# A change to a kernel

A Trainium2 kernel in Tile for eight cores. Each change is traced through the code before it is run; then its result is given, and at the end why.

## The inputs

From the reference program:

~~~python
D_MODEL = 2048
BATCH = 1
SEQ = 512
DEPTH = 1
N_MIXERS = 4
HEAD_DIM = 128
N_HEADS = D_MODEL // HEAD_DIM
D_FF = 4 * D_MODEL
EPS = 1e-6
NEG = -1e30
BIG = 1e4
CONV_WIDTH = 3
NSA_KV_GROUPS = 4
NSA_HPG = N_HEADS // NSA_KV_GROUPS
CMP_LEN = 32
CMP_STRIDE = 16
SEL_LEN = 64
SEL_TOPK = 16
WINDOW = 512
Q_BLOCK = 128
SEL_Q_CHUNK = 64
POOL_WINDOWS = (2, 4, 8, 16)
POOL_GROUP = D_MODEL // len(POOL_WINDOWS)
NSA_IN_WIDTH = N_HEADS * HEAD_DIM + 6 * NSA_KV_GROUPS * HEAD_DIM + 3 * N_HEADS
kernel_name = 'hybrid_interleaved_conv_nsa_pool_stickbreak'
_drawn_inputs = setup_float32
def setup_float32(seed: int = 0) -> dict:
    key = jax.random.key(0)
    ks = iter(jax.random.split(key, 32))
    f32 = jnp.float32
    D, dh, L = D_MODEL, HEAD_DIM, CMP_LEN
    nA, nB, nC, nD = (_n_layers_of(kd) for kd in range(N_MIXERS))
    def nrm(shape, fan_in, mult=1.0):
        return jax.random.normal(next(ks), shape, f32) * (mult * fan_in ** -0.5)
    def gain(shape):
        return 1.0 + 0.05 * jax.random.normal(next(ks), shape, f32)
    return {
        'x': jax.random.normal(next(ks), (BATCH, SEQ, D), f32),
        'mix_norm': gain((DEPTH, D)),
        'mlp_norm': gain((DEPTH, D)),
        'mlp_w1': nrm((DEPTH, D, D_FF), D),
        'mlp_w2': nrm((DEPTH, D_FF, D), D_FF),
        'conv_w_in': nrm((nA, D, 3 * D), D),
        'conv_w': nrm((nA, CONV_WIDTH, D), CONV_WIDTH),
        'conv_w_out': nrm((nA, D, D), D),
        'nsa_w_in': nrm((nB, D, NSA_IN_WIDTH), D),
        'nsa_q_gain': gain((nB, dh)),
        'nsa_k_gain': gain((nB, 3, dh)),
        'nsa_cmp_pos': 0.5 * jax.random.normal(next(ks), (nB, 2, L, dh), f32),
        'nsa_cmp_w1': nrm((nB, 2, L * dh, dh), L * dh),
        'nsa_cmp_w2': nrm((nB, 2, dh, dh), dh),
        'nsa_w_out': nrm((nB, N_HEADS * dh, D), N_HEADS * dh),
        'pool_w': nrm((nC, len(POOL_WINDOWS), POOL_GROUP, POOL_GROUP), POOL_GROUP),
        'pool_scale': gain((nC, D)),
        'sb_w_in': nrm((nD, D, 3 * N_HEADS * dh), D),
        'sb_q_gain': gain((nD, dh)),
        'sb_k_gain': gain((nD, dh)),
        'sb_w_out': nrm((nD, N_HEADS * dh, D), N_HEADS * dh),
    }
def setup_float32(seed=0):
    import zlib
    import numpy as np
    out = dict(_drawn_inputs(seed))
    spreads = {}
    factors = {}
    for name, (base, spread) in spreads.items():
        noise = np.random.default_rng([zlib.crc32(name.encode()), seed]).standard_normal(out[name].shape)
        drawn = base * np.exp(spread * noise) if base else spread * noise
        out[name] = jnp.asarray(drawn.astype(out[name].dtype))
    for name, factor in factors.items():
        out[name] = (out[name] * factor).astype(out[name].dtype)
    return out
def setup_inputs():
    return {k: jnp.asarray(v).astype(jnp.bfloat16) for k, v in setup_float32(0).items()}
~~~

## The kernel

This version passes the check below.

~~~python
from concourse import bass, mybir
from concourse.masks import make_identity
D, S, NCORE, FF = 2048, 512, 8, 8192
CH = D // NCORE
FC = FF // NCORE
KT = D // 128
H = S // 2
EPS = 1e-6
BF, F32 = mybir.dt.bfloat16, mybir.dt.float32
ALU = mybir.AluOpType
ACTF = mybir.ActivationFunctionType
ENG = mybir.EngineType
EVENS_ODDS = list(range(0, KT, 2)) + list(range(1, KT, 2))
CORES = ("core_a", "core_b", "hbm")
GROUPS = [list(range(8))]
def input_shard_spec():
    return {
        "conv_w_out": (None, None, CORES),
        "mlp_w1": (None, None, CORES),
        "mlp_w2": (None, None, CORES),
    }
def kernel(tc, ins, outs):
    nc = tc.nc
    out = outs[0]
    x = ins["x"][0]
    w_in = ins["conv_w_in"][0].rearrange("(k p) (j c) -> p k j c", p=128, j=3)
    w_out = ins["conv_w_out"][0].rearrange("(k p) c -> p k c", p=128)
    w1 = ins["mlp_w1"][0].rearrange("(k p) c -> p k c", p=128)
    w2 = ins["mlp_w2"][0].rearrange("(r f p) c -> p r f c", p=128, r=8)
    with (
        tc.tile_pool(name="const", bufs=1) as const,
        tc.tile_pool(name="wts", bufs=1) as wts,
        tc.tile_pool(name="act", bufs=1) as act,
        tc.tile_pool(name="big", bufs=8) as big,
        tc.tile_pool(name="mid", bufs=4) as mid,
        tc.tile_pool(name="tmp", bufs=2) as tmp,
        tc.tile_pool(name="ps", bufs=1, space=bass.MemoryType.PSUM) as ps,
        tc.manual_schedule(engines={ENG.PE, ENG.SP, ENG.Activation, ENG.DVE}),
    ):
        def bank(i, dt=F32):
            return ps.tile([128, 512 if dt == F32 else 1024], dt, tag=f"b{i}", name=f"b{i}")
        count = [0]
        def gather(dst, src):
            dst = dst[:]
            count[0] += 1
            with tc.collective(replica_groups=GROUPS, shared_outs=[dst], sems=1, stream=f"s{count[0] % 4}") as cc:
                (recv,) = cc.sems
                inc = cc.remote_dma_broadcast_einops(dst, src, remote_sem=recv, repeat="R p f -> S p R f")
                cc.wait_inc(recv, inc, acquire=[dst])
        local = [list(range(4)), list(range(2))]
        xr = [act.tile([128, 2, len(local[h]) * 128], BF, tag=f"s{2 - h}", name=f"xr{h}") for h in range(2)]
        xo = act.tile([128, 4, CH], BF, name="xo")
        grow = const.tile([KT, 128], BF, name="grow")
        rows = const.tile([4, 2 * 128], BF, name="rows")
        junk = const.tile([128, 512], BF, name="junk")
        nc.vector.memset(junk[:], 0.0)
        warm = const.tile([128, 2], F32, name="warm")
        nc.vector.memset(warm[:], 1.0)
        ident = const.tile([128, 128], BF, name="ident")
        make_identity(nc, ident[:])
        ones = const.tile([128, 1], BF, name="ones")
        nc.gpsimd.memset(ones[:], 1.0)
        xc = x.rearrange("(c p) d -> p c d", p=128)
        gain_rows = ins["mix_norm"][0].rearrange("(k p) -> k p", p=128)
        order = local[0] + [k for k in EVENS_ODDS if k not in local[0]]
        win = [big.tile([128, 4, 3, CH], BF, tag="big", name=f"win{g}") for g in range(4)]
        def wk(k, j, m):
            i = order.index(k)
            return win[i // 4][:, i % 4, j, m * 128 : (m + 1) * 128]
        def paced(dst, src, after):
            d = nc.sync.dma_start(dst, src)
            if after is not None:
                tc.add_manual_dep(d.ins, after.ins.name, mybir.DependencyInfo(mybir.DependencyClass.Sync, mybir.DependencyReason.DATA), reason="pace loads")
        def load_win(i, after=None, n=2):
            for i in range(i, i + n):
                paced(win[i // 4][:, i % 4], w_in[:, order[i], :, own], after)
        nc.scalar.dma_start(xr[0][:], xc[:, 0:2, 0 : len(local[0]) * 128])
        nc.scalar.dma_start(grow[:], gain_rows)
        nc.scalar.sqrt(warm[:], warm[:])
        pid = nc.sync.partition_id()
        own = bass.ds(pid * CH, CH)
        load_win(0, n=1)
        nc.sync.dma_start(xo[:, 0:2, :], xc[:, 0:2, own])
        load_win(1)
        nc.sync.dma_start(xr[1][:], xc[:, 2:4, 0 : len(local[1]) * 128])
        load_win(3)
        wo = wts.tile([128, KT, CH], BF, name="wo")
        w1s = wts.tile([128, KT, FC], BF, name="w1s")
        w2s = wts.tile([128, 8, 8, CH], BF, name="w2s")
        loads1 = [(w1s[:, k : k + 4, q : q + 256], w1[:, k : k + 4, q : q + 256]) for q in range(0, FC, 256) for k in range(0, KT, 4)]
        loads2 = loads1[12:] + [(w2s[:, f // 2, r : r + 4, :], w2[:, r : r + 4, f // 2, :]) for f in range(0, 16, 2) for r in (0, 4)]
        wps = bank(0)
        for _ in range(6):
            nc.tensor.matmul(wps[:], junk[:, 0:128], junk[:], start=True, stop=True)
        gains = const.tile([128, KT], F32, name="gains")
        pid_v = nc.vector.partition_id()
        own_gain = [gains[:, bass.ds(pid_v * 2 + m, 1)] for m in range(2)]
        vec = const.tile([128, 8], F32, name="vec")
        xL = [act.tile([128, len(local[h]), H], BF, tag=f"s{3 + h}", name=f"xL{h}") for h in range(2)]
        xT0 = [mid.tile([128, 8, H], BF, tag="mid", name=f"xT0{m}") for m in range(2)]
        xT1 = big.tile([128, KT, H], BF, tag="big", name="xT1")
        xT1v = xT1[:].rearrange("p (r m) t -> p r m t", r=8)
        xoT = act.tile([128, 2, 2, H], BF, name="xoT")
        xsh = act.tile([128, 2, 2, H], BF, tag="s0", name="xsh")
        rb = const.tile([128, S], F32, name="rb")
        rb2 = const.tile([128, S], F32, name="rb2")
        def rowcols(i, dst, src, n, times=1):
            vps = bank(i, BF)
            for m in range(times):
                nc.tensor.transpose(vps[:, m * n : (m + 1) * n], src[:, m * 128 : (m + 1) * 128], ident[0:n, 0:n])
            nc.vector.tensor_copy(dst[:, 0 : n * times], vps[:, 0 : n * times])
        def own_transposed(tps, h, m):
            for c in range(2):
                nc.tensor.transpose(tps[:, (2 * m + c) * 128 : (2 * m + c + 1) * 128], xo[:, 2 * h + c, m * 128 : (m + 1) * 128], ident[:])
        def own_evac(tps, h, m):
            ev = nc.vector.tensor_scalar(xsh[:, h, m, :], tps[:, m * H : (m + 1) * H], own_gain[m], None, ALU.mult)
            nc.scalar.copy(xoT[:, h, m, :], tps[:, m * H : (m + 1) * H])
            return ev
        rowcols(5, gains, grow, KT)
        def local_transposed(tps, src, ks):
            for i, k in enumerate(ks):
                for c in range(2):
                    nc.tensor.transpose(tps[:, (2 * i + c) * 128 : (2 * i + c + 1) * 128], src[:, c, k * 128 : (k + 1) * 128], ident[:])
        def local_evac(tps, h, ks):
            for i, k in enumerate(ks):
                piece = tps[:, i * H : (i + 1) * H]
                if k % 2 == 0:
                    nc.vector.tensor_scalar(xL[h][:, k, :], piece, gains[:, k : k + 1], None, ALU.mult)
                else:
                    nc.scalar.mul(xL[h][:, k, :], piece, gains[:, k : k + 1])
        pieces = [(6, local[0][0:1]), (7, local[0][1:2]), (3, local[0][2:])]
        tpl = [bank(i, BF) for i, ks in pieces]
        for tps, (_, ks) in zip(tpl, pieces):
            local_transposed(tps, xr[0], ks)
            local_evac(tps, 0, ks)
        own_act = bass.ds(nc.scalar.partition_id() * CH, CH)
        def xT(k):
            return xL[0][:, k, :] if k in local[0] else xT0[k % 2][:, k // 2, :]
        def shared_stats(sumsq, tag):
            st = const.tile([128, 8], BF, name=f"st{tag}")
            nc.vector.tensor_copy(st[:, 0:4], sumsq[:])
            nc.vector.tensor_tensor(st[:, 4:8], sumsq[:], st[:, 0:4], ALU.subtract)
            SS = const.tile([128, 8, 8], BF, name=f"SS{tag}")
            gather(SS, st[:])
            return SS
        def mean_eps(SS, tag):
            r = const.tile([128, 4], F32, name=f"r{tag}")
            nc.vector.tensor_reduce(r[:], SS[:].rearrange("p r (h c) -> p c r h", h=2), mybir.AxisListType.XY, ALU.add)
            nc.vector.tensor_scalar(r[:], r[:], 1.0 / D, EPS, ALU.mult, ALU.add)
            return r
        def share_sumsq():
            ss = const.tile([128, 4], F32, name="ss")
            for c in range(4):
                scr = tmp.tile([128, CH], BF, tag="scr", name="scr")
                nc.scalar.activation(scr[:], xo[:, c, :], ACTF.Square, accum_out=ss[:, c : c + 1])
            return shared_stats(ss, "x")
        def rstds(SSx):
            rstd = mean_eps(SSx, "x")
            nc.vector.reciprocal(rstd[:], rstd[:])
            nc.scalar.sqrt(rstd[:], rstd[:])
            hl = const.tile([128, 2, 4], BF, name="hl")
            nc.vector.tensor_copy(hl[:, 0, :], rstd[:])
            nc.vector.tensor_tensor(hl[:, 1, :], rstd[:], hl[:, 0, :], ALU.subtract)
            return hl
        def rstds_by_row(hl):
            rps = bank(7)
            for c in range(4):
                for i in range(2):
                    nc.tensor.matmul(rps[:, c * 128 : (c + 1) * 128], hl[:, i, c : c + 1].to_broadcast([128, 128]), ident[:], start=i == 0, stop=i == 1)
            nc.scalar.copy(rb[:], rps[:])
            for h in range(2):
                nc.vector.tensor_tensor(rb2[:, h * H : (h + 1) * H], rb[:, h * H : (h + 1) * H], rb[:, h * H : (h + 1) * H], ALU.mult)
        tap = lambda t, m: vec[:, 4 * m + t : 4 * m + t + 1]
        ysh = act.tile([128, 2, 2, H], BF, tag="s1", name="ysh")
        u = [act.tile([128, S + 2], F32, name=f"u{m}") for m in range(2)]
        for m in range(2):
            nc.vector.memset(u[m][:, 0:2], 0.0)
        Y = [[None, None], [None, None]]
        def conv(h, parts):
            a, b = h * H, (h + 1) * H
            ys = [tmp.tile([128, H], F32, name="y", tag="y") for _ in parts]
            now = lambda m: u[m][:, 2 + a : 2 + b]
            for m, pc, pv in parts:
                nc.vector.tensor_tensor(now(m), pc, rb2[:, a:b], ALU.mult)
            for m, pc, pv in parts:
                nc.vector.tensor_tensor(now(m), now(m), pv, ALU.mult)
            for (m, pc, pv), y in zip(parts, ys):
                nc.vector.tensor_scalar(y[:], now(m), tap(2, m), None, ALU.mult)
            for t in (1, 0):
                for (m, pc, pv), y in zip(parts, ys):
                    nc.vector.scalar_tensor_tensor(y[:], u[m][:, t + a : t + b], tap(t, m), y[:], ALU.mult, ALU.add)
            for y in ys:
                nc.vector.tensor_tensor(y[:], y[:], rb[:, a:b], ALU.mult)
            return ys
        def gate(h, m, y, pb):
            nc.vector.tensor_tensor(ysh[:, h, m, :], y[:], pb, ALU.mult)
            Y[h][m] = mid.tile([128, 8, H], BF, tag="mid", name=f"Y{h}{m}")
            gather(Y[h][m], ysh[:, h, m, :])
        accs = [[], []]
        def acc(h, m, j):
            if h == 1 and j == 0:
                return accs[1][2 + m][:, 0:H]
            return accs[h][2][:, m * H : (m + 1) * H] if j == 0 else accs[h][m][:, (j - 1) * H : j * H]
        def contract(h, k, src, first, last, groups):
            for m, j in groups:
                mm = nc.tensor.matmul(acc(h, m, j), wk(k, j, m), src, start=first and (j == 1 or (j == 0 and (m == 0 or h == 1))), stop=last and (j == 2 or (j == 0 and (m == 1 or h == 1))))
            return mm
        def share_own(m):
            tpo = bank(7 - m, BF)
            own_transposed(tpo, 0, m)
            ev = own_evac(tpo, 0, m)
            gather(xT0[m], xsh[:, 0, m, :])
            return ev
        groups = [(0, 1), (0, 2), (0, 0), (1, 1), (1, 2), (1, 0)]
        accs[0] = [bank(i) for i in range(3)]
        for i, k in enumerate(order):
            mm = contract(0, k, xT(k), i == 0, i == KT - 1, groups)
            if i == 0:
                ev = share_own(0)
                load_win(5, ev)
            if i == len(local[0]) - 2:
                tpl = bank(6, BF)
                local_transposed(tpl, xr[1], local[1])
                local_evac(tpl, 1, local[1])
            if i == len(local[0]) - 1:
                load_win(7, ev, n=3)
                accs[1] = [bank(i) for i in range(3, 6)]
                for k1 in local[1]:
                    mm = contract(1, k1, xL[1][:, k1, :], k1 == 0, False, groups[:5])
                    if k1 == 1:
                        ev = share_own(1)
                nc.sync.dma_start(xo[:, 2:4, :], xc[:, 2:4, own])
                load_win(10, ev)
                nc.scalar.dma_start(rows[0:3, :], ins["conv_w"][0, :, own_act])
                nc.scalar.dma_start(rows[3:4, :], ins["mlp_norm"][0:1, own_act])
                SSx = share_sumsq()
            if i == 4:
                load_win(12, mm)
            if i == 6:
                load_win(14, mm)
            if i == 10:
                tpo = bank(7, BF)
                for m in range(2):
                    own_transposed(tpo, 1, m)
                for m in range(2):
                    nc.vector.tensor_scalar(xsh[:, 1, m, :], tpo[:, m * H : (m + 1) * H], own_gain[m], None, ALU.mult)
                    gather(xT1v[:, :, m, :], xsh[:, 1, m, :])
                nc.scalar.copy(xoT[:, 1].rearrange("p m t -> p (m t)"), tpo[:, 0 : 2 * H])
                rowcols(6, vec, rows, 4, 2)
                hl = rstds(SSx)
            if 10 <= i < 14:
                q = slice(4 * i - 40, 4 * i - 36)
                paced(wo[:, q, :], w_out[:, q, :], mm)
        rstds_by_row(hl)
        ys = conv(0, [(m, acc(0, m, 1), acc(0, m, 2)) for m in range(2)])
        for m in range(2):
            gate(0, m, ys[m], acc(0, m, 0))
        n = 0
        rest = [k for k in EVENS_ODDS if k not in local[1]]
        for m, j in ((0, 1), (0, 2), (1, 1), (1, 2), (0, 0), (1, 0)):
            if (m, j) == (1, 0):
                accs[1].append(bank(2))
                rest += local[1]
            for i, k in enumerate(rest):
                mm = contract(1, k, xL[1][:, k, :] if k in local[1] else xT1[:, k, :], i == 0 and len(rest) == KT, i == len(rest) - 1, [(m, j)])
                if i % 7 == 6 and n < 10:
                    paced(*loads1[n], mm)
                    n += 1
            if j == 2:
                Y[1][m] = conv(1, [(m, acc(1, m, 1), acc(1, m, 2))])[0]
            if j == 0:
                gate(1, m, Y[1][m], acc(1, m, 0))
        x1T = act.tile([128, 2, S], BF, tag="s3", name="x1T")
        zsh = act.tile([128, 2, 2, H], BF, tag="s0", name="zsh")
        sq1 = act.tile([128, 2, 2, H], BF, tag="s2", name="sq1")
        Z = [[None, None], [None, None]]
        for h in range(2):
            for m in range(2):
                p = bank((6, 7, 0, 1)[2 * h + m])
                for mk in range(2):
                    for r in range(8):
                        mm = nc.tensor.matmul(p[:, 0:H], wo[:, 2 * r + mk, m * 128 : (m + 1) * 128], Y[h][mk][:, r, :], start=mk == 0 and r == 0, stop=mk == 1 and r == 7)
                    if h == 0 and n < 12:
                        paced(*loads1[n], mm)
                        n += 1
                t = tmp.tile([128, H], F32, name="t", tag="y")
                nc.vector.tensor_tensor(t[:], p[:, 0:H], xoT[:, h, m, :], ALU.add)
                nc.vector.tensor_scalar(zsh[:, h, m, :], t[:], vec[:, 4 * m + 3 : 4 * m + 4], None, ALU.mult)
                Z[h][m] = act.tile([128, 8, H], BF, name=f"Z{h}{m}")
                gather(Z[h][m], zsh[:, h, m, :])
                nc.scalar.copy(x1T[:, m, h * H : (h + 1) * H], t[:])
                nc.scalar.activation(sq1[:, h, m, :], t[:], ACTF.Square)
        def stats1():
            ssp = bank(4)
            for c in range(4):
                for m in range(2):
                    nc.tensor.matmul(ssp[:, c : c + 1], sq1[:, c // 2, m, (c % 2) * 128 : (c % 2 + 1) * 128], ones[:], start=m == 0, stop=m == 1)
            ssb = const.tile([128, 4], F32, name="ssb")
            nc.vector.tensor_copy(ssb[:], ssp[:, 0:4])
            SS.append(shared_stats(ssb, "1"))
        def by_token(c):
            tps = bank(5 + c % 2, BF)
            for m in range(2):
                nc.tensor.transpose(tps[:, m * 128 : (m + 1) * 128], x1T[:, m, c * 128 : (c + 1) * 128], ident[:])
            nc.vector.tensor_copy(x1[:, c, :], tps[:, 0:CH])
        SS = []
        x1 = act.tile([128, 4, CH], F32, name="x1")
        ash = act.tile([128, 2, 8, H], BF, name="ash")
        A = [[None] * 4 for _ in range(2)]
        n = 0
        for h in range(2):
            for f in range(8):
                p = bank((2, 3, 0, 1)[f % 4])
                for mk in range(2):
                    for r in range(8):
                        mm = nc.tensor.matmul(p[:, 0:H], w1s[:, 2 * r + mk, f * 128 : (f + 1) * 128], Z[h][mk][:, r, :], start=mk == 0 and r == 0, stop=mk == 1 and r == 7)
                for _ in range(2 if h == 0 and f < 4 else 1):
                    paced(*loads2[n], mm)
                    n += 1
                relu = tmp.tile([128, H], F32, name="relu", tag="y")
                nc.scalar.activation(relu[:], p[:, 0:H], ACTF.Relu)
                nc.vector.tensor_tensor(ash[:, h, f, :], relu[:], relu[:], ALU.mult)
                if h == 1 and f == 0:
                    stats1()
                if h == 1 and 2 <= f < 6:
                    by_token(f - 2)
                if f % 2:
                    A[h][f // 2] = big.tile([128, 8, 2 * H], BF, tag="big", name=f"A{h}{f}")
                    gather(A[h][f // 2], ash[:, h, f - 1 : f + 1, :].rearrange("p f t -> p (f t)"))
        r2 = mean_eps(SS[0], "1")
        nc.vector.reciprocal(r2[:], r2[:])
        osh = act.tile([128, 4, CH], BF, tag="s1", name="osh")
        b = 4
        for c in range(4):
            h, o = c // 2, (c % 2) * 128
            for lo, hi in ((0, 256),) if c < 3 else ((0, 192), (192, 256)):
                p = bank(b)
                b += 1
                for f in range(8):
                    for r in range(8):
                        nc.tensor.matmul(p[:, 0 : hi - lo], A[h][f // 2][:, r, (f % 2) * H + o : (f % 2) * H + o + 128], w2s[:, f, r, lo:hi], start=f == 0 and r == 0, stop=f == 7 and r == 7)
                b %= 8
                nc.vector.scalar_tensor_tensor(osh[:, c, lo:hi], p[:, 0 : hi - lo], r2[:, c : c + 1], x1[:, c, lo:hi], ALU.mult, ALU.add)
                if lo == 0:
                    O = mid.tile([128, 8, CH], BF, tag="mid", name=f"O{c}")
                gather(O[:, :, lo:hi], osh[:, c, lo:hi])
            nc.sync.dma_start(out[0, c * 128 : (c + 1) * 128, :].rearrange("p (r f) -> p r f", r=8), O[:])
~~~

## The check

Each version is built for the chip and then run in the instruction-level simulator with its race detector on. The run must end, and the outputs must be finite and agree with the reference within bounds. A version can fail by a data race, a semaphore race, a deadlock, NaN or inf, wrong values, a read of memory that it has not written, or a refusal by the build. The simulator fills memory that was never written with NaN and refuses most reads of bytes that still belong to an earlier tile. Tile gives a tile its slot at its first write; tiles of one tag take their slots in the order in which the code first writes them, while other ready work may be reordered; a deadlock over slots is found when the kernel is built.

## Change 1, to the kernel above

~~~diff
--- before.py
+++ after.py
@@ -47,7 +47,7 @@
                 (recv,) = cc.sems
                 inc = cc.remote_dma_broadcast_einops(dst, src, remote_sem=recv, repeat="R p f -> S p R f")
                 cc.wait_inc(recv, inc, acquire=[dst])
-        local = [list(range(4)), list(range(2))]
+        local = [list(range(3)), list(range(3))]
         xr = [act.tile([128, 2, len(local[h]) * 128], BF, tag=f"s{2 - h}", name=f"xr{h}") for h in range(2)]
         xo = act.tile([128, 4, CH], BF, name="xo")
         grow = const.tile([KT, 128], BF, name="grow")
@@ -255,7 +255,7 @@
         ys = conv(0, [(m, acc(0, m, 1), acc(0, m, 2)) for m in range(2)])
         for m in range(2):
             gate(0, m, ys[m], acc(0, m, 0))
-        n = 0
+        n = done = 0
         rest = [k for k in EVENS_ODDS if k not in local[1]]
         for m, j in ((0, 1), (0, 2), (1, 1), (1, 2), (0, 0), (1, 0)):
             if (m, j) == (1, 0):
@@ -263,7 +263,8 @@
                 rest += local[1]
             for i, k in enumerate(rest):
                 mm = contract(1, k, xL[1][:, k, :] if k in local[1] else xT1[:, k, :], i == 0 and len(rest) == KT, i == len(rest) - 1, [(m, j)])
-                if i % 7 == 6 and n < 10:
+                done += 1
+                if done % 7 == 0 and n < 10:
                     paced(*loads1[n], mm)
                     n += 1
             if j == 2:
~~~

### Trace

1. Hunks.
 - Hunk 1: `local` goes from [0..3],[0,1] to [0,1,2],[0,1,2]. This touches `xr`, `xL`, `order`, `pieces`, `xT(k)`, `rest`, the triggers at `len(local[0]) - 2` and `- 1`, tags s1 to s4, and banks 3 and 6.
 - Hunk 2: adds the counter `done`.
 - Hunk 3: the pacing test becomes `done % 7 == 0`. It touches the `loads1` DMAs on the SP queue.

2. Shapes. Both `xr` become [128,2,384], loaded from `0 : len(local[h]) * 128`, that is 384 columns. Both `xL` become [128,3,256]. `xL[1][:, 2, :]` now exists; its writer is `local_evac(tpl, 1, local[1])`, with k=2 on the VectorE branch. `gains[:, 2:3]` comes from `rowcols(5, gains, grow, KT)`. The new read is written first.

3. Order. `order` = 0,1,2,4,6,8,10,12,14,3,5,7,9,11,13,15, which is 16 entries. The loads cover 0; 1,2; 3,4; 5,6; 7,8,9; 10,11; 12,13; 14,15. Each index appears once, and `wk` uses the same `order.index(k)`. The (7, n=3) and (10) loads are now emitted at i=2 instead of i=3, still before their readers. The loads at i=4 and i=6 pace on `mm` values already emitted.

4. Who supplies k=3 in half 0? `xT(3)` now gives `xT0[1][:, 1, :]`. `gather(xT0[1], ...)` is emitted by `share_own(1)` at i=2, inside the k1 loop, and k=3 is read at i=9. Row r=1, m=1 holds channels 256+128..511, which is block 3. Gains are applied by `own_gain`. Value and order close.

5. PSUM. `pieces` gives bank 3 only k=2. At i=1, `local_transposed(tpl, xr[1], local[1])` writes 3*2*128 = 768 bf16 columns of bank 6, out of 1024; that is 1536 of 2048 bytes. Bank 6 is evacuated by VectorE for k=0 and 2 and by ScalarE for k=1. Can those two reads collide in the bank? They are accesses to one tile that Tile serializes per bank. `share_own(1)` then takes bank 6 as a new tile, whose first write waits for those three evacuations; all are emitted before it, so no cycle forms.

6. Half-1 accumulation. k1=0 passes first=True, setting start for (0,1), (0,0) and (1,1) in banks 3, 5 and 4. The j=2 groups overwrite on cleared bits: the PSUM page of the Trainium skill says a first matmul clears the whole bank's bits over its quadrants. k1=1 and 2 accumulate. `rest` then has 13 entries, 4..14 even and 3..15 odd; 3+13 = 16 blocks. Stop falls at i=12.

7. Last group. For (1,0), `rest += local[1]` makes 16, so `len(rest) == KT` holds and start fires at i=0 in bank 2. Its final entries 0,1,2 read `xL[1]`. With 13 entries the first-flag test is false, as the earlier groups need. Bank 2's old tile is released by `gate(0, m, ...)`, emitted earlier.

8. Pacing. The old test would fire once per 13-entry group. `done` reaches 65 after five groups, so n=9 there; done=70 falls at i=4 of the last group and gives n=10. The later loop issues 10 and 11 under `n < 12`, and `loads2` starts with `loads1[12:]`. All 16 `w1s` blocks are loaded. Each DMA waits on a matmul already emitted, so SP's in-order queue has no backward wait.

9. Tag reuse. s1: `xr[1]`, `ysh`, `osh`; s2: `xr[0]`, `sq1`; s3: `xL[0]`, `x1T`; s4: `xL[1]` alone. Each old tile's last reader precedes the successor's writer. The maxima of s1, s2 and s3 stay 2048 bytes. s4 grows from 1024 to 1536.

10. Space, in bytes per partition, with 32-byte padding.
 - wts: 8192+32768+32768 = 73728.
 - big: 8*8192 = 65536. mid: 4*4096 = 16384. tmp: 2*(512+1024) = 3072.
 - act: xo 2048, s0 to s3 8192, s4 1536, xoT 2048, u 2*2080, Z 16384, x1 4096, ash 8192 = 46656.
 - const: 6304 for the named arrays plus 480 for statistics = 6784.

11. Correction to step 10: `scr` is 512 bytes and `y` 1024, so 3072 stands. The sum is 212160. The Trainium skill puts usable SBUF at about 208 KiB, leaving about 700. Padding to 128 bytes would give 213376, over the limit; the 32-byte reading of the pool's padding fits. Any further reserve is not printed.

12. Weighing. No race, unwritten read or wait cycle appears. The riskiest new access is half 1's read of `xL[1][:, 2, :]`, closed by `local_evac(tpl, 1, local[1])`. The remaining risk is the 512-byte growth against the SBUF limit. The forecast is a pass.

Verdict before the run: it passes the check (chance of passing: 83 in 100).

### Result

The version passed the check.

## Why change 1 passed

A near version read memory that it had not written, or went out of bounds:

~~~text
concourse.bass_interp.WorkerFailure: Worker process crashed during simulation: 1 (exit code 1), 2 (exit code 1), 3 (exit code 1), 4 (exit code 1), 5 (exit code 1), 6 (exit code 1), 7 (exit code 1), 8 (exit code 1)
Worker 1 raised RuntimeError: Attempt to read data for sbuf tensor w1s_150 (id: 20) accessed memory that's uninitialized
(The other workers' errors are in this exception's `raised`, and on stderr.)
~~~

From that version to this one:

~~~diff
--- before.py
+++ after.py
@@ -256,5 +256,5 @@
         for m in range(2):
             gate(0, m, ys[m], acc(0, m, 0))
-        n = 0
+        n = done = 0
         rest = [k for k in EVENS_ODDS if k not in local[1]]
         for m, j in ((0, 1), (0, 2), (1, 1), (1, 2), (0, 0), (1, 0)):
@@ -264,5 +264,6 @@
             for i, k in enumerate(rest):
                 mm = contract(1, k, xL[1][:, k, :] if k in local[1] else xT1[:, k, :], i == 0 and len(rest) == KT, i == len(rest) - 1, [(m, j)])
-                if i % 7 == 6 and n < 10:
+                done += 1
+                if done % 7 == 0 and n < 10:
                     paced(*loads1[n], mm)
                     n += 1
~~~

The easiest place to break is the count of `w1s` loads. `loads2 = loads1[12:] + ...` assumes that blocks 0 to 11 of `loads1` have already been issued, by the half-1 contraction loop (capped at `n < 10`) and the output-projection loop (`n < 12`). The second loop issues at most four, one per (m, mk) while `h == 0`, so the first must issue at least eight.

Shortening `local[1]`'s complement to 13 entries makes `i % 7 == 6` fire once in each of five groups, and twice in the 16-entry last group: 7. Adding 4 gives 11, so `loads1[11]`, that is `w1s[:, 12:16, 512:768]`, is never loaded. The near version's message names `w1s_150` as uninitialized; the first such read is likely the f = 4 matmul at h = 0, mk = 0, r = 6.

Here `done += 1` counts across groups. After 65 trips n is 9, and trip 70 makes it 10; the later loop issues blocks 10 and 11, and `loads2` the last four. The original kernel's 14-entry groups fired twice each, reaching the same 10.

The deciding rule comes from the code's counts and the check's refusal of unwritten reads.

On a chip. No chip run of this version is shown, and a pass in the simulator leaves that open.

The trace in hindsight. The forecast was right. 

Step 8 decides it: n = 9 after five groups, 10 at `done` = 70, then blocks 10 and 11, all recounted. It saw that the old test fires once per 13-entry group, but did not carry that to 7 + 4 = 11. Step 12 named the `xL[1][:, 2, :]` read as riskiest; that read is sound, but the near version failed on `w1s`.

The sum in steps 10 and 11, 212160 bytes, recounts. Step 11 leaned on 32-byte padding and left a further reserve open; the pass settles that the build finds room.

To carry over. When a change shortens a loop that also issues paced loads, recount the loads issued over every group and compare the total with the fixed index from which the next list of loads begins.
